# A change to a kernel

A Trainium2 kernel in Tile. Each change is traced through the code before it is run; then its result is given, and at the end why.

## The inputs

From the reference program:

~~~python
D_MODEL = 1024
BATCH = 1
SEQ = 512
DEPTH = 2
N_MIXERS = 2
N_REC_LAYERS = (DEPTH + 1) // 2
N_ATT_LAYERS = DEPTH // 2
EPS = 1e-6
D_RNN = D_MODEL
RG_BLOCKS = 4
RG_BW = D_RNN // RG_BLOCKS
CONV_W = 4
RG_C = 8.0
H_ATT = 16
D_QK = 64
D_V = 64
D_LAT = 128
H_IDX = 8
D_IDX = 64
TOPK_MAX = 256
Q_BLOCK = 128
ATT_SCALE = D_QK ** -0.5
IDX_W_SCALE = (H_IDX ** -0.5) * (D_IDX ** -0.5)
ATT_IN_SPLITS = [H_ATT * D_QK,
                 H_ATT * D_QK + D_LAT,
                 H_ATT * D_QK + D_LAT + H_IDX * D_IDX,
                 H_ATT * D_QK + D_LAT + H_IDX * D_IDX + D_IDX]
ATT_IN_DIM = ATT_IN_SPLITS[-1] + H_IDX
NUM_BUCKETS = 32
MAX_DISTANCE = 128
MAX_EXACT = NUM_BUCKETS // 2
D_FF = 4 * D_MODEL
kernel_name = "hybrid_rglru_dsa_sqrelu_trunk"
_drawn_inputs = setup_inputs
def setup_inputs(seed: int = 0) -> dict:
    key = jax.random.key(seed)
    ks = jax.random.split(key, 24)
    nr, na, L = N_REC_LAYERS, N_ATT_LAYERS, DEPTH
    f32 = jnp.float32
    def nrm(k, shape, scale):
        return jax.random.normal(k, shape, f32) * scale
    u = jax.random.uniform(ks[10], (nr, D_RNN), f32, 0.9, 0.999)
    return {
        "x": jax.random.normal(ks[0], (BATCH, SEQ, D_MODEL), f32),
        "norm_mix_g": 1.0 + nrm(ks[1], (L, D_MODEL), 0.02),
        "norm_mlp_g": 1.0 + nrm(ks[2], (L, D_MODEL), 0.02),
        "final_norm_g": 1.0 + nrm(ks[3], (D_MODEL,), 0.02),
        "rec_w_in": nrm(ks[4], (nr, D_MODEL, 2 * D_RNN), D_MODEL ** -0.5),
        "rec_conv_w": nrm(ks[5], (nr, CONV_W, D_RNN), CONV_W ** -0.5),
        "rec_conv_b": nrm(ks[6], (nr, D_RNN), 0.01),
        "rec_w_a": nrm(ks[7], (nr, RG_BLOCKS, RG_BW, RG_BW), RG_BW ** -0.5),
        "rec_b_a": nrm(ks[8], (nr, D_RNN), 0.01),
        "rec_w_x": nrm(ks[9], (nr, RG_BLOCKS, RG_BW, RG_BW), RG_BW ** -0.5),
        "rec_b_x": nrm(ks[11], (nr, D_RNN), 0.01),
        "rec_lambda": jnp.log(u) - jnp.log1p(-u),
        "rec_w_out": nrm(ks[12], (nr, D_RNN, D_MODEL), D_RNN ** -0.5),
        "att_w_in": nrm(ks[13], (na, D_MODEL, ATT_IN_DIM), D_MODEL ** -0.5),
        "att_kv_norm_g": 1.0 + nrm(ks[14], (na, D_LAT), 0.02),
        "att_w_uk": nrm(ks[15], (na, H_ATT, D_QK, D_LAT), D_LAT ** -0.5),
        "att_w_uv": nrm(ks[16], (na, H_ATT, D_LAT, D_V), D_LAT ** -0.5),
        "att_w_o": nrm(ks[17], (na, H_ATT * D_V, D_MODEL), (H_ATT * D_V) ** -0.5),
        "rel_bias": nrm(ks[18], (NUM_BUCKETS, H_ATT), 0.2),
        "mlp_w_up": nrm(ks[19], (L, D_MODEL, D_FF), D_MODEL ** -0.5),
        "mlp_w_down": nrm(ks[20], (L, D_FF, D_MODEL), D_FF ** -0.5),
    }
def setup_inputs(seed=0):
    import zlib
    import numpy as np
    out = dict(_drawn_inputs(seed))
    spreads = {}
    factors = {'norm_mix_g': 3.211,
     'final_norm_g': 2.981,
     'rec_conv_b': 2.992,
     'rec_b_a': 8.0,
     'rec_b_x': 8.0,
     'att_kv_norm_g': 8.0,
     'rel_bias': 3.512}
    for name, (base, spread) in spreads.items():
        noise = np.random.default_rng([zlib.crc32(name.encode()), seed]).standard_normal(out[name].shape)
        drawn = base * np.exp(spread * noise) if base else spread * noise
        out[name] = __import__('jax').numpy.asarray(drawn.astype(out[name].dtype))
    for name, factor in factors.items():
        out[name] = (out[name] * factor).astype(out[name].dtype)
    return out
~~~

## The kernel

This version passes the check below. Parts that the changes do not touch are left out, as marked.

~~~python
import math
from contextlib import ExitStack
import numpy as np
import concourse.bass as bass
import concourse.tile as tile
from concourse import mybir
from concourse.masks import make_identity
from concourse._compat import with_exitstack
F32 = mybir.dt.float32
F32R = mybir.dt.float32r
BF16 = mybir.dt.bfloat16
AF = mybir.ActivationFunctionType
ALU = mybir.AluOpType
P = 128
S = 512
D = 1024
KT = D // P
FF = 4096
NFF = FF // P
CH = 16
NH = 16
NPAIR = NH // 2
H_IDX = 8
D_IDX = 64
EPS = 1e-6
IDX_SCALE = (H_IDX ** -0.5) * (D_IDX ** -0.5)
NEG = -1.0e38
NEG_SCORE = -3.0e38
TOPK = 128
WR = 3
WH = 4
NB = 70
NWARM = 10
LO_POOL = {97, 98, 99, 101} | set(range(103, 117))
SCORE_POOL = {(1, 4), (1, 5), (1, 6), (2, 6), (2, 7)}
V_DVE = {(0, 1), (0, 2)}
ATT_HEAD = ("q q M q F p1 p1 q L3 q L1 L2 p1 q p2 p2 L0 p2 p1 k0 k1 p2 p1 p1 q A1 A0 v00 v01 p1 v02 n0 k2 n1 v03 q "
            "p2 p1 p1000")
ATT_LOOP = "KAa0Bk1b2xyzeGnfgm"
V_ITER = 6
WO_ITER = 4
BL = 2
TL = 2
VL = 1
PRM = {}
_off = 0
for _n, _w in (("g_mix0", 8), ("g_mlp0", 8), ("g_mix1", 8), ("g_mlp1", 8), ("g_fin", 8),
               ("conv_w", 32), ("conv_b", 8), ("b_a", 8), ("b_x", 8), ("lam", 8), ("kvg", 1)):
    PRM[_n] = (_off, _w)
    _off += _w
NPRM = _off
A_KIWI, A_QI, A_C, A_Q = 0, 1, 5, 6
def lin_units(w, kts, mts, lead=2):
    kts = list(kts)
    mts = list(mts)
    units = []
    ng = len(kts) // 8
    if lead:
        grp = mts[:lead]
        for g in range(ng - 1):
            for m in grp:
                units.append((w, [(k, m) for k in kts[g * 8:g * 8 + 8]]))
        last = kts[(ng - 1) * 8:]
        blocks = [(k, m) for m in grp for k in last[:6]]
        blocks += [(k, m) for k in last[6:] for m in grp]
        for i in range(lead):
            units.append((w, blocks[i * 8:i * 8 + 8]))
    for m in mts[lead:]:
        for g in range(ng):
            units.append((w, [(k, m) for k in kts[g * 8:g * 8 + 8]]))
    return units
def build_plan():
    plan = {}
    seq = []
    def add(name, units):
        plan[name] = (len(seq), units)
        seq.extend(units)
    add("xr0", [("w_in", [(k, m) for k in (2 * i, 2 * i + 1) for m in range(8, 12)]) for i in range(4)])
# ... lines 79 to 87 left out
    add("ga2", lin_units("w_in", range(8), range(2, 8), 0))
    add("w_out", lin_units("w_out", range(8), range(8), 3))
    for l in range(2):
        if l == 1:
            add("a_idx", lin_units("w_att", range(8), range(0, 5)))
            add("a_c", lin_units("w_att", range(8), [A_C], 0))
            add("uk", [("uk", [(0, j) for j in range(g * 8, g * 8 + 8)]) for g in range(2)])
            add("a_q", lin_units("w_att", range(8), range(A_Q, A_Q + 8), 0))
            add("uv", [("uv", [(0, j) for j in range(8)])])
            add("w_o", lin_units("w_o", range(8), range(8), 3))
        for c in range(2):
            add(f"up{l}{c}", lin_units(f"up{l}", range(8), range(c * CH, c * CH + CH), 2 if c == 0 else 0))
            add(f"dn{l}{c}", lin_units(f"dn{l}", range(c * CH, c * CH + CH), range(8), 2))
    return plan, seq
PLAN, SEQ = build_plan()
NU = len(SEQ)
@with_exitstack
def tile_trunk(ctx: ExitStack, tc: tile.TileContext, xT, wu, prm, bias, out):
    nc = tc.nc
    cpool = ctx.enter_context(tc.tile_pool(name="cpool", bufs=1))
    big = ctx.enter_context(tc.tile_pool(name="big", bufs=NB))
    wraw = ctx.enter_context(tc.tile_pool(name="wraw", bufs=WR))
    whl = ctx.enter_context(tc.tile_pool(name="whl", bufs=WH))
    small = ctx.enter_context(tc.tile_pool(name="small", bufs=4))
    psum = ctx.enter_context(tc.tile_pool(name="psum", bufs=8, space=bass.MemoryType.PSUM))
    cnt = [0]
    def bt(dt, name):
        cnt[0] += 1
        return big.tile([P, S], dt, tag="b", name=f"{name}_{cnt[0]}")
    def pt(name):
        cnt[0] += 1
        return psum.tile([P, S], F32, tag="ps", name=f"{name}_{cnt[0]}")
    def st(w, name):
        cnt[0] += 1
        return small.tile([P, w], F32, tag=f"s{w}", name=f"{name}_{cnt[0]}")
    warm = bt(BF16, "warm")
    nc.vector.memset(warm, 0.0)
    wps = pt("warm")
    for _ in range(NWARM):
        nc.tensor.matmul(wps, lhsT=warm[:, :P], rhs=warm, start=True, stop=True)
    x = [cpool.tile([P, S], F32, name=f"x{k}") for k in range(KT)]
    prm_sb = cpool.tile([P, NPRM], F32, name="prm_sb")
    nc.scalar.dma_start(prm_sb, prm)
    pre_raw = {}
    def pc(name, j):
        o = PRM[name][0] + j
        return prm_sb[:, o:o + 1]
    ident = cpool.tile([P, P], F32, name="ident")
    make_identity(nc, ident)
    ones = cpool.tile([P, P], F32, name="ones")
    nc.gpsimd.memset(ones, 1.0)
    ones_r = cpool.tile([P, P], F32R, name="ones_r")
    nc.vector.tensor_copy(ones_r, ones)
    inv_d = cpool.tile([P, 2], F32, name="inv_d")
    nc.gpsimd.memset(inv_d[:, 0:1], 1.0 / D)
    nc.gpsimd.memset(inv_d[:, 1:2], 1.0 / P)
    identb = cpool.tile([P, P], BF16, name="identb")
    nc.vector.tensor_copy(identb, ident)
    prepped = {}
    state = {"next": 0}
    def lo_engine(u):
        return nc.gpsimd if u in LO_POOL else nc.vector
    UK0 = PLAN["uk"][0]
    def load_raw(u):
        raw = wraw.tile([P, 1024], F32, tag="raw", name=f"raw_{u}")
        if u == 0:
            nc.sync.dma_start(raw[:, :S], wu[u][:, :S])
            nc.sync.dma_start(x[0], xT[:, 0])
            nc.sync.dma_start(raw[:, S:], wu[u][:, S:])
        else:
            nc.sync.dma_start(raw, wu[u])
        return raw
    def prep(u):
        raw = pre_raw.pop(u) if u in pre_raw else load_raw(u)
        if UK0 <= u < UK0 + 2:
            h = []
            l = []
            for j in range(2):
                hh = bt(F32R, "ukh")
                nc.scalar.copy(hh, raw[:, j * S:(j + 1) * S])
                ll = bt(F32R, "ukl")
                nc.gpsimd.tensor_sub(ll, raw[:, j * S:(j + 1) * S], hh)
                h.append(hh)
                l.append(ll)
            prepped[u] = (h, l)
            return
        wh = whl.tile([P, 1024], F32R, tag="wh", name=f"wh_{u}")
        wl = whl.tile([P, 1024], F32R, tag="wl", name=f"wl_{u}")
        for c in ((slice(0, S), slice(S, 2 * S)) if u == 0 else (slice(0, 2 * S),)):
            nc.scalar.copy(wh[:, c], raw[:, c])
            lo_engine(u).tensor_sub(wl[:, c], raw[:, c], wh[:, c])
        prepped[u] = (wh, wl)
    def prep_to(n):
        while state["next"] < min(n, NU):
            prep(state["next"])
            state["next"] += 1
        for u in range(state["next"], min(n + RA, NU)):
            if u not in pre_raw:
                pre_raw[u] = load_raw(u)
    LA = WH - 1
    RA = 1
    WO0 = PLAN["w_o"][0]
    def unit(u):
        n = u + 1 + LA
        if u < WO0:
            n = min(n, WO0)
        prep_to(n)
        return prepped.pop(u)
    def mm3(ps, wh, wl, xh, xl, first, last):
        nc.tensor.matmul(ps, lhsT=wh, rhs=xh, start=first, stop=False)
        nc.tensor.matmul(ps, lhsT=wh, rhs=xl, start=False, stop=False)
        nc.tensor.matmul(ps, lhsT=wl, rhs=xh, start=False, stop=last)
    class Phase:
        def __init__(self, name, xh, xl, k0=0):
            self.u, self.units = PLAN[name]
            self.xh, self.xl, self.k0 = xh, xl, k0
            self.i = 0
            self.total = {}
            for _, blocks in self.units:
                for _, m in blocks:
                    self.total[m] = self.total.get(m, 0) + 1
            self.seen = {}
            self.acc = {}
        def step(self):
            wh, wl = unit(self.u + self.i)
            done = []
            for b, (k, m) in enumerate(self.units[self.i][1]):
                if m not in self.acc:
                    self.acc[m] = pt("mm")
                    self.seen[m] = 0
                c = slice(b * P, (b + 1) * P)
                self.seen[m] += 1
                mm3(self.acc[m], wh[:, c], wl[:, c], self.xh[k - self.k0], self.xl[k - self.k0],
                    self.seen[m] == 1, self.seen[m] == self.total[m])
                if self.seen[m] == self.total[m]:
                    done.append((m, self.acc.pop(m)))
            self.i += 1
            return done
        def run(self, evac, hooks=None):
            for i in range(len(self.units)):
                for m, ps in self.step():
                    evac(m, ps)
                for fn in (hooks or {}).get(i, ()):
                    fn()
    def split(src, name, lo=None):
        h = bt(F32R, name + "h")
        nc.vector.tensor_copy(h, src)
        l = bt(F32R, name + "l")
        (lo or nc.vector).tensor_sub(l, src, h)
        return h, l
    class Norm:
        def __init__(self, g):
            self.g = g
            self.xh = [None] * KT
            self.xl = [None] * KT
            self.acc = None
        def feed(self, k):
            self.feed_split(k)
            self.feed_sq(k)
        def feed_split(self, k):
            if self.g is not None:
                h = bt(F32R, "xh")
                nc.scalar.activation(h, x[k], AF.Identity, scale=pc(self.g, k))
                l = bt(F32R, "xl")
                nc.vector.scalar_tensor_tensor(out=l, in0=x[k], scalar=pc(self.g, k), in1=h,
                                               op0=ALU.mult, op1=ALU.subtract)
                self.xh[k] = h
                self.xl[k] = l
        def feed_sq(self, k):
            sq = bt(F32, "sq")
            nc.scalar.square(sq, x[k])
            if self.acc is None:
                self.acc = sq
            else:
                nc.gpsimd.tensor_add(self.acc, self.acc, sq)
        def mean(self):
            return tok_mean([self.acc], 0)
    def tok_mean(accs, col, ts=range(4)):
        ps = pt("st")
        for t in ts:
            for i, acc in enumerate(accs):
                nc.tensor.matmul(ps[:, t:t + 1], lhsT=acc[:, t * P:(t + 1) * P],
                                 rhs=inv_d[:, col:col + 1], start=(i == 0), stop=(i == len(accs) - 1))
        return ps
    def rsqrt_tok(m, w=4):
        s = st(w, "sq")
        nc.scalar.sqrt(s, m)
        y = st(w, "y")
        nc.vector.reciprocal(y, s)
        t = st(w, "t")
        nc.vector.tensor_mul(t, y, y)
        nc.vector.scalar_tensor_tensor(out=t, in0=t, scalar=-0.5, in1=m, op0=ALU.mult, op1=ALU.mult)
        nc.vector.scalar_tensor_tensor(out=y, in0=t, scalar=1.5, in1=y, op0=ALU.add, op1=ALU.mult)
        return y
    def diag(y, act=False):
        yh = small.tile([P, 4], F32R, tag="yh", name=f"yh_{cnt[0]}", bufs=1)
# ... lines 284 to 299 left out
    def bcast(dg, name):
        ps = pt("bc")
        nc.tensor.matmul(ps, lhsT=ones_r, rhs=dg[0], start=True, stop=False)
        nc.tensor.matmul(ps, lhsT=ones_r, rhs=dg[1], start=False, stop=True)
        b = bt(F32, name)
        nc.scalar.copy(b, ps)
        return b
    def mean_eps(ps):
        m = st(4, "me")
        nc.vector.tensor_scalar(out=m, in0=ps[:, 0:4], scalar1=EPS, scalar2=None, op0=ALU.add)
        return m
# ... lines 311 to 331 left out
    def softplus_lam():
# ... lines 333 to 335 left out
        ab = st(8, "ab")
        nc.vector.tensor_max(ab, nl, lam)
        e = st(8, "e")
        nc.scalar.activation(e, ab, AF.Exp, scale=-1.0)
        den = st(8, "den")
        nc.vector.tensor_scalar(out=den, in0=e, scalar1=2.0, scalar2=None, op0=ALU.add)
        rden = small.tile([P, 8], F32, tag="rden", name="rden")
        nc.vector.reciprocal(rden, den)
        sv = small.tile([P, 8], F32, tag="sv", name="sv")
        nc.vector.tensor_mul(sv, e, rden)
        s2 = small.tile([P, 8], F32, tag="s2", name="s2")
        nc.vector.tensor_mul(s2, sv, sv)
        qv = small.tile([P, 8], F32, tag="qv", name="qv")
# ... lines 349 to 352 left out
        mx = small.tile([P, 8], F32, tag="mx", name="mx")
        nc.vector.tensor_scalar(out=mx, in0=nl, scalar1=0.0, scalar2=None, op0=ALU.max)
        c8 = cpool.tile([P, 8], F32, name="c8")
        nc.vector.scalar_tensor_tensor(out=c8, in0=qv, scalar=2.0, in1=mx, op0=ALU.mult, op1=ALU.add)
        nc.vector.tensor_scalar(out=c8, in0=c8, scalar1=8.0, scalar2=None, op0=ALU.mult)
        c8n = cpool.tile([P, 8], F32, name="c8n")
# ... lines 359 to 370 left out
        for mt, ps in items:
# ... lines 372 to 389 left out
    blk = {}
    def gates_mm(n):
        u0, _ = PLAN[f"g{n}"]
# ... lines 393 to 402 left out
        blk[n] = {"ps": prs}
# ... lines 404 to 415 left out
        blk[n] = {"r": rr, "i": ii}
    def gates_i(n):
        for mi in range(2):
            nc.vector.tensor_mul(blk[n]["i"][mi], blk[n]["i"][mi], xc[2 * n + mi])
# ... lines 420 to 432 left out
    def gates_s2(n):
        for a, th, a2 in blk[n]["a"]:
            nc.vector.scalar_tensor_tensor(out=th, in0=a2, scalar=1.0, in1=th, op0=ALU.add, op1=ALU.mult)
    def gates_s3(n):
        for mi in range(2):
            nc.scalar.sqrt(blk[n]["a"][mi][1], blk[n]["a"][mi][1])
    def gates_s4(n):
        for mi in range(2):
            m = 2 * n + mi
            a, th, _ = blk[n]["a"][mi]
            nc.vector.tensor_mul(th, th, blk[n]["i"][mi])
            h = bt(F32, "hs")
            nc.vector.tensor_tensor_scan(out=h, data0=a, data1=th, initial=0.0, op0=ALU.mult, op1=ALU.add)
            hs[m] = h
        blk.pop(n)
    GA = 0.044715
    GC = math.sqrt(2.0 / math.pi)
    gz = {}
    def ga_g(m, ps):
        g = bt(F32, "g")
        nc.vector.tensor_mul(g, ps, rbx["r"])
        gz[m] = [g, None]
    def ga_sq(m):
        z = bt(F32, "z")
        nc.scalar.square(z, gz[m][0])
        gz[m][1] = z
    def ga_z(m):
        g, z = gz[m]
        nc.vector.scalar_tensor_tensor(out=z, in0=z, scalar=1.0 / GA, in1=g, op0=ALU.add, op1=ALU.mult)
    def ga_tanh(m):
        z = gz[m][1]
        nc.scalar.activation(z, z, AF.Tanh, scale=GC * GA)
    def ga_gh(m):
        g = gz[m][0]
        nc.vector.scalar_tensor_tensor(out=g, in0=g, scalar=0.5, in1=hs[m], op0=ALU.mult, op1=ALU.mult)
    def ga_y(m):
        g, z = gz.pop(m)
        nc.vector.scalar_tensor_tensor(out=z, in0=z, scalar=1.0, in1=g, op0=ALU.add, op1=ALU.mult)
        yh[m] = bt(F32R, "yh")
        nc.scalar.copy(yh[m], z)
        gz[m] = z
    def ga_yl(m):
        yl[m] = bt(F32R, "yl")
        nc.vector.tensor_sub(yl[m], gz.pop(m), yh[m])
    def evs(d, fn):
        for m, ps in d:
            fn(m, ps)
    pst = pt("st")
    def sq_mm(k):
        for t in range(4):
            nc.tensor.matmul(pst[:, t:t + 1], lhsT=sqa[k][:, t * P:(t + 1) * P], rhs=inv_d[:, 0:1],
                             start=(k == 0 and t == 0), stop=(k == KT - 1 and t == 3))
    def ga_step(ph):
        evs(ph.step(), ga_g)
# ... lines 487 to 557 left out
    def residual(nx):
        def ev(m, ps):
            nc.vector.tensor_add(x[m], x[m], ps)
            nx.feed(m)
        return ev
    nx = Norm("g_mlp0")
    Phase("w_out", yh, yl).run(residual(nx))
    def mlp(l, nin, nout):
# ... lines 566 to 568 left out
        def ev_up(m, ps):
            t = bt(F32, "t")
            nc.scalar.activation(t, ps, AF.Relu)
            h = bt(F32R, "hh")
            nc.scalar.square(h, t)
            nc.gpsimd.tensor_mul(t, t, t)
            lo = bt(F32R, "hl")
            nc.vector.tensor_sub(lo, t, h)
            hh.append(h)
            hl.append(lo)
        def mk_dn(c):
            def ev_dn(m, ps):
                t = bt(F32, "t")
                nc.vector.tensor_mul(t, ps, r2[0])
                nc.vector.tensor_add(x[m], x[m], t)
                if c == 1:
                    nout.feed(m)
            return ev_dn
        box = {}
        def st0():
            h = bt(F32R, "ah")
            nc.scalar.copy(h, nin.acc)
            lo = bt(F32R, "al")
            nc.vector.tensor_sub(lo, nin.acc, h)
            box["a"] = (h, lo)
        def st1():
            ps = pt("bc")
            nc.tensor.matmul(ps, lhsT=ones_r, rhs=box["a"][0], start=True, stop=False)
            nc.tensor.matmul(ps, lhsT=ones_r, rhs=box["a"][1], start=False, stop=True)
            r = bt(F32, "r2B")
            nc.vector.tensor_scalar(out=r, in0=ps, scalar1=1.0 / D, scalar2=EPS, op0=ALU.mult, op1=ALU.add)
            nc.vector.reciprocal(r, r)
            r2.append(r)
        for c in range(2):
            hh.clear()
            hl.clear()
            Phase(f"up{l}{c}", nin.xh, nin.xl).run(ev_up, {2: [st0], 4: [st1]} if c == 0 else None)
            ph = Phase(f"dn{l}{c}", list(hh), list(hl), c * CH)
            if l == 0 or c == 0:
# ... lines 608 to 612 left out
    rq = small.tile([P, 4], F32, tag="rq", name="rq")
    rq2 = small.tile([P, 4], F32, tag="rq2", name="rq2")
    ab = {}
    def att_st0():
        m = mean_eps(nx2.mean())
        y = rsqrt_tok(m)
        nc.vector.reciprocal(rq2, m)
        nc.vector.tensor_copy(rq, y)
        ab["d"] = diag(y)
    def att_st1():
        ab["r"] = bcast(ab["d"], "rB1")
        ab["r8"] = bt(F32, "rB8")
        nc.scalar.mul(ab["r8"], ab["r"], 0.125)
    kih = bt(F32R, "kih")
    kil = bt(F32R, "kil")
    wt = cpool.tile([P, 4, 8], F32, name="wt")
    score = {}
    for t in (1, 2, 3):
        score[t] = bt(F32, "score")
        w = (t + 1) * P
        nc.gpsimd.memset(score[t][:, :w], 0.0)
        nc.gpsimd.affine_select(out=score[t][:, t * P:w], in_=score[t][:, t * P:w],
                                compare_op=ALU.is_ge, fill=NEG_SCORE, base=0,
                                pattern=[[-1, P]], channel_multiplier=1)
    mask = {t: cpool.tile([P, (t + 1) * P], BF16, name=f"mask{t}") for t in (1, 2, 3)}
    def idx_head(h, q):
        for t in (1, 2, 3):
            w = (t + 1) * P
            ps = pt("ix")
            lt = q[:, t * P:(t + 1) * P]
            nc.tensor.matmul(ps[:, :w], lhsT=lt, rhs=kih[:, :w], start=True, stop=False)
            nc.tensor.matmul(ps[:, :w], lhsT=lt, rhs=kil[:, :w], start=False, stop=True)
            rl = bt(F32, "rl")
            nc.scalar.activation(rl[:, :w], ps[:, :w], AF.Relu)
            if (t, h) in SCORE_POOL:
                nc.gpsimd.tensor_scalar(out=rl[:, :w], in0=rl[:, :w], scalar1=wt[:, t, h:h + 1], scalar2=1.0,
                                        op0=ALU.mult, op1=ALU.mult)
                nc.gpsimd.tensor_add(score[t][:, :w], score[t][:, :w], rl[:, :w])
            else:
                nc.vector.scalar_tensor_tensor(out=score[t][:, :w], in0=rl[:, :w], scalar=wt[:, t, h:h + 1],
                                               in1=score[t][:, :w], op0=ALU.mult, op1=ALU.add)
    def stack(src, qa, qb, lo):
        nc.scalar.copy(qa[0:64], src[0:64])
        nc.scalar.copy(qb[64:128], src[64:128])
        lo.tensor_sub(qa[64:128], src[0:64], qa[0:64])
        lo.tensor_sub(qb[0:64], src[64:128], qb[64:128])
    qi = {}
    def ev_idx(m, ps):
        if m == A_KIWI:
            ab["kiwi"] = ps
        else:
            qa = bt(F32R, "qia")
            qb = bt(F32R, "qib")
            stack(ps, qa, qb, nc.vector)
            qi[2 * (m - A_QI)] = qa
            qi[2 * (m - A_QI) + 1] = qb
    def ev_kiwi():
            ps = ab["kiwi"]
            rB = ab["r"]
            kf = bt(F32, "kf")
            nc.vector.tensor_mul(kf[0:64], ps[0:64], rB[0:64])
            nc.scalar.copy(kih[0:64], kf[0:64])
            nc.scalar.copy(kih[64:128], kf[0:64])
            nc.vector.tensor_sub(kil[0:64], kf[0:64], kih[0:64])
            nc.vector.tensor_sub(kil[64:128], kf[0:64], kih[0:64])
            raw = bt(F32, "kiwi")
            nc.scalar.copy(raw, ps)
            kw["raw"] = raw
    kw = {}
    def kiwi_w():
            raw = kw["raw"]
            pw = pt("pw")
            for t in range(4):
                nc.tensor.transpose(pw[:, t * P:(t + 1) * P], raw[:, t * P:(t + 1) * P], ident)
            for t in range(4):
                nc.vector.tensor_scalar(out=wt[:, t, :], in0=pw[:, t * P + 64:t * P + 72],
                                        scalar1=rq2[:, t:t + 1], scalar2=IDX_SCALE,
                                        op0=ALU.mult, op1=ALU.mult)
    wk = {}
    def topk_round(grp):
        m8 = {}
        src = {}
        for t in grp:
            w = (t + 1) * P
            m8[t] = st(8, "m8")
            src[t] = wk.get(t, score[t])
            nc.vector.max(out=m8[t], in_=src[t][:, :w])
        for t in grp:
            w = (t + 1) * P
            if t not in wk:
                wk[t] = bt(F32, "work")
            nc.vector.match_replace(out=wk[t][:, :w], in_to_replace=m8[t], in_values=src[t][:, :w],
                                    imm_value=NEG_SCORE)
    def topk_mask(t):
        w = (t + 1) * P
        nc.vector.tensor_tensor(out=wk[t][:, :w], in0=wk[t][:, :w], in1=score[t][:, :w], op=ALU.is_equal)
        nc.scalar.mul(mask[t][:, :w], wk[t][:, :w], NEG)
    def topk_steps():
        for i in range(TOPK // 8):
            topk_round((1, 3 - i % 2))
            yield
        topk_mask(1)
        for _ in range(TOPK // 16):
            topk_round((2, 3))
            yield
        topk_mask(2)
        topk_mask(3)
        yield
    tk = topk_steps()
    def pump(n):
        for _ in range(n):
            next(tk, None)
    cc = []
    cb = {}
    def ev_c(ps):
        sq = bt(F32, "csq")
        nc.scalar.square(sq, ps)
        cb["sq"] = sq
        cb["raw"] = bt(F32, "craw")
        nc.scalar.activation(cb["raw"], ps, AF.Identity, scale=pc("kvg", 0))
    def c_mean():
        pm = tok_mean([cb["sq"]], 1)
        v = st(4, "cv")
        nc.vector.tensor_mul(v, pm[:, 0:4], rq2)
        nc.vector.tensor_scalar(out=v, in0=v, scalar1=EPS, scalar2=None, op0=ALU.add)
        cb["y"] = rsqrt_tok(v)
        nc.vector.tensor_mul(cb["y"], cb["y"], rq)
        cb["d"] = diag(cb["y"], True)
    def c_fin():
        sB = bcast(cb["d"], "sB")
        cf = bt(F32, "cf")
        nc.gpsimd.tensor_mul(cf, cb["raw"], sB)
        h = bt(F32R, "ch")
        nc.scalar.copy(h, cf)
        l = bt(F32R, "cl")
        nc.gpsimd.tensor_sub(l, cf, h)
        cc.extend((h, l))
    def idx2(j):
        for h in (2 * j, 2 * j + 1):
            idx_head(h, qi.pop(h))
    Phase("a_idx", nx2.xh, nx2.xl).run(ev_idx, {
        0: [att_st0],
        1: [att_st1, ev_kiwi],
        2: [kiwi_w, lambda: idx2(0)],
        3: [lambda: idx2(1)],
        4: [lambda: idx2(2), lambda: idx2(3)],
    })
    pump(2)
    for m, ps in Phase("a_c", nx2.xh, nx2.xl).step():
        ev_c(ps)
    pump(4)
    ukh = []
    ukl = []
    for g in range(2):
        h, l = unit(UK0 + g)
        ukh += h
        ukl += l
    qs = []
    def ev_q(m, ps):
        qf = bt(F32, "qf")
        if qs:
            nc.vector.tensor_mul(qf, ps, ab["r8"])
        else:
            nc.scalar.copy(qf, ps)
            nc.gpsimd.tensor_mul(qf, qf, ab["r8"])
        qa = bt(F32R, "qa")
        qb = bt(F32R, "qb")
        stack(qf, qa, qb, nc.gpsimd)
        qs.append((qa, qb))
    vh = {}
    vl = {}
    vw = []
    def v_group(j, t):
        if not vw:
            vw.extend(unit(PLAN["uv"][0]))
        wh, wl = vw
        ps = pt("v")
        tc_ = slice(t * P, (t + 1) * P)
        jc = slice(j * S, (j + 1) * S)
        nc.tensor.matmul(ps, lhsT=cc[0][:, tc_], rhs=wh[:, jc], start=True, stop=False)
        nc.tensor.matmul(ps, lhsT=cc[1][:, tc_], rhs=wh[:, jc], start=False, stop=False)
        nc.tensor.matmul(ps, lhsT=cc[0][:, tc_], rhs=wl[:, jc], start=False, stop=True)
        vf = bt(F32, "vf")
        nc.scalar.copy(vf, ps)
        vh[t, j] = bt(F32R, "vh")
        nc.scalar.copy(vh[t, j], vf)
        vl[t, j] = bt(F32R, "vl")
        (nc.vector if (j, t) in V_DVE else nc.gpsimd).tensor_sub(vl[t, j], vf, vh[t, j])
    ph = Phase("a_q", nx2.xh, nx2.xl)
    kst = {}
    bts = {}
    def load_bias(h):
        b = bt(F32, "bias")
        nc.sync.dma_start(b, bias[:, h])
        nc.gpsimd.affine_select(out=b[:, 3 * P:], in_=b[:, 3 * P:], compare_op=ALU.is_ge, fill=NEG, base=0,
                                pattern=[[-1, P]], channel_multiplier=1)
        bts[h] = b
    kps = {}
    def k_head(h):
        c = slice((h % 4) * P, (h % 4) * P + P)
        ps = pt("k")
        mm3(ps, ukh[h // 4][:, c], ukl[h // 4][:, c], cc[0], cc[1], True, True)
        kps[h] = ps
    def k_ev(h):
        ps = kps.pop(h)
        kh = bt(F32R, "kh")
        nc.scalar.copy(kh, ps)
        kl = bt(F32R, "kl")
        nc.vector.tensor_sub(kl, ps, kh)
        kst[h] = (kh, kl)
    probs = {}
    stat = {}
    def qk(h, part):
        q = qs[h // 2][h % 2]
        kh, kl = kst[h]
        b = bts[h]
        if part == 0:
            sx = small.tile([P, 12], F32, tag="s12", name=f"stat_{h}", bufs=6)
            stat[h] = (sx[:, 0:4], sx[:, 4:8], sx[:, 8:12])
            base = pt("qk")
            sp = bt(F32, "pa")
            probs[h] = {0: sp[:, 0:P], 1: sp[:, P:3 * P]}
        else:
            kst.pop(h)
            bts.pop(h)
        rs, nm, _ = stat[h]
        todo = []
        for t in ((0, 1) if part == 0 else (2, 3)):
            w = (t + 1) * P
            n = max(256, w)
            pst = base[:, t * 256:t * 256 + n] if t < 2 else pt("qk")[:, :n]
            lt = q[:, t * P:(t + 1) * P]
            nc.tensor.matmul(pst, lhsT=lt, rhs=kh[:, :n], start=True, stop=False)
            nc.tensor.matmul(pst, lhsT=lt, rhs=kl[:, :n], start=False, stop=(t == 0))
            if t:
                nc.tensor.matmul(pst, lhsT=identb, rhs=mask[t][:, :n], start=False, stop=True)
            if part:
                probs[h][t] = bt(F32, "pb")[:, :w]
            todo.append((t, w, pst))
        todos[h, part] = (todo, b)
    todos = {}
    def qk_t(h, part):
        rs, nm, _ = stat[h]
        todo, b = todos[h, part]
        for t, w, pst in todo:
            bs = b[:, (3 - t) * P:(3 - t) * P + w]
            nc.vector.tensor_tensor_reduce(out=probs[h][t], in0=pst[:, :w], in1=bs, scale=-1.0, scalar=3.0e38,
                                           op0=ALU.add, op1=ALU.min, accum_out=nm[:, t:t + 1])
    def qk_e(h, part):
        rs, nm, _ = stat[h]
        todo, _ = todos.pop((h, part))
        for t, w, pst in todo:
            nc.scalar.activation(probs[h][t], probs[h][t], AF.Exp, bias=nm[:, t:t + 1], scale=-1.0,
                                 accum_out=rs[:, t:t + 1])
    def norm_p(h, part):
        rs, _, ri = stat[h]
        c = slice(2 * part, 2 * part + 2)
        nc.vector.reciprocal(ri[:, c], rs[:, c])
        for t in ((0, 1) if part == 0 else (2, 3)):
            nc.gpsimd.tensor_scalar(out=probs[h][t], in0=probs[h][t], scalar1=ri[:, t:t + 1], scalar2=1.0,
                                    op0=ALU.mult, op1=ALU.mult)
    pts = {}
    LAY = (((0, 0), (1, 0), (2, 0), (3, 0)),
           ((3, 3), (2, 2), (3, 2)),
           ((1, 1), (2, 1), (3, 1)))
    tps = {}
    def tr(h, i):
        lay = LAY[i]
        ps = pt("tr")
        z = (4 - len(lay)) * P
        for j, (t, s) in enumerate(lay):
            nc.tensor.transpose(ps[:, z + j * P:z + (j + 1) * P], probs[h][t][:, s * P:(s + 1) * P], ident)
        tps[h, i] = ps
    def tr_ev(h, i):
        ps = tps.pop((h, i))
        z = (4 - len(LAY[i])) * P
        th = bt(F32R, "pth")
        tl = bt(F32R, "ptl")
        if i == 1:
            nc.gpsimd.memset(th.bitcast(F32)[:, :z], 0.0)
            nc.gpsimd.memset(tl.bitcast(F32)[:, :z], 0.0)
        nc.scalar.copy(th[:, z:], ps[:, z:])
        nc.vector.tensor_sub(tl[:, z:], ps[:, z:], th[:, z:])
        pts.setdefault(h, []).append((th, tl))
    os_ = []
    def pv_head(h):
        p0, p1, p2 = pts.pop(h)
        j = h // 8
        c = slice((h // 2 % 4) * P, (h // 2 % 4) * P + P)
        ps = pt("o")
        items = ((0, p0, 0, 0), (1, p2, 128, 128), (3, p1, 0, 256), (2, p1, 256, 256))
        for i, (s, pp, mo, o) in enumerate(items):
            for n in range(3):
                nc.tensor.matmul(ps[:, o:], lhsT=(vl if n == 2 else vh)[s, j][:, c], rhs=pp[n % 2][:, mo:mo + S - o],
                                 start=(i == 0 and n == 0), stop=(i == 3 and n == 2))
        ops[h] = ps
    ops = {}
    def pv_ev(h):
        ps = ops.pop(h)
        if h % 2 == 0:
            os_.append((bt(F32R, "oh"), bt(F32R, "ol")))
        oh, ol = os_[h // 2]
        r = slice((h % 2) * 64, (h % 2) * 64 + 64)
        nc.scalar.copy(oh[r], ps[r])
        nc.vector.tensor_sub(ol[r], ps[r], oh[r])
    def q_step():
        for m, ps in ph.step():
            ev_q(m, ps)
    def k_full(h):
        k_head(h)
        k_ev(h)
    def a_full(h):
        qk(h, 0)
        qk_t(h, 0)
        qk_e(h, 0)
    for w in ATT_HEAD.split():
        if w[0] == "p":
            pump(int(w[1:]))
        elif w[0] == "k":
            k_full(int(w[1:]))
        elif w[0] == "A":
            a_full(int(w[1:]))
        elif w[0] == "n":
            norm_p(int(w[1:]), 0)
        elif w[0] == "M":
            c_mean()
        elif w[0] == "F":
            c_fin()
        elif w[0] == "L":
            load_bias(int(w[1:]))
        elif w[0] == "q":
            q_step()
        elif w[0] == "v":
            v_group(int(w[1]), int(w[2]))
    ACTS = {
        "K": (1, k_head), "k": (1, k_ev),
        "A": (0, lambda h: qk(h, 0)), "a": (0, lambda h: qk_t(h, 0)), "e": (0, lambda h: qk_e(h, 0)),
        "n": (0, lambda h: norm_p(h, 0)),
        "B": (-BL, lambda h: qk(h, 1)), "b": (-BL, lambda h: qk_t(h, 1)), "f": (-BL, lambda h: qk_e(h, 1)),
        "m": (-BL, lambda h: norm_p(h, 1)),
        "0": (-BL - TL, lambda h: tr(h, 0)), "1": (-BL - TL, lambda h: tr(h, 1)),
        "2": (-BL - TL, lambda h: tr(h, 2)),
        "x": (-BL - TL, lambda h: tr_ev(h, 0)), "y": (-BL - TL, lambda h: tr_ev(h, 1)),
        "z": (-BL - TL, lambda h: tr_ev(h, 2)),
        "G": (-BL - TL - VL, pv_head), "g": (-BL - TL - VL, pv_ev),
    }
    for i in range(2, NH + BL + TL + VL):
        if i + 2 < NH:
            load_bias(i + 2)
        if V_ITER <= i < V_ITER + 4:
            v_group(1, i - V_ITER)
        if i == WO_ITER:
            prep_to(WO0 + LA)
        for a in ATT_LOOP:
            d, fn = ACTS[a]
            if 0 <= i + d < NH and not (i + d < 2 and a in "Aaen") and not (i + d < 3 and a in "Kk"):
                fn(i + d)
    nx3 = Norm("g_mlp1")
    Phase("w_o", [a for a, _ in os_], [b for _, b in os_]).run(residual(nx3))
    gx = []
    class Final:
        def __init__(self):
            self.acc = None
        def feed(self, k):
            g = bt(F32, "gx")
            nc.gpsimd.tensor_scalar(out=g, in0=x[k], scalar1=pc("g_fin", k), scalar2=1.0,
                                    op0=ALU.mult, op1=ALU.mult)
            gx.append(g)
            sq = bt(F32, "sq")
            nc.scalar.square(sq, x[k])
            if self.acc is None:
                self.acc = sq
                dummy = st(4, "dummy")
                nc.scalar.sqrt(dummy[:, 0:1], ones[:, 0:1])
            else:
                nc.gpsimd.tensor_add(self.acc, self.acc, sq)
    nf = Final()
    ph, ev, r2 = mlp(1, nx3, nf)
    for _ in range(len(ph.units) - 2):
        for m, ps in ph.step():
            ev(m, ps)
    last = [(unit(ph.u + ph.i + j), ph.units[ph.i + j][1]) for j in range(2)]
    gl = bt(F32, "gx")
    gx.append(gl)
    sql = bt(F32, "sq")
    HS = S // 2
    for half in range(2):
        hc = slice(half * HS, (half + 1) * HS)
        ps = pt("mm")[:, :HS]
        n = 0
        for (wh, wl), blocks in last:
            for b, (k, _) in enumerate(blocks):
                c = slice(b * P, (b + 1) * P)
                n += 1
                mm3(ps, wh[:, c], wl[:, c], ph.xh[k - ph.k0][:, hc], ph.xl[k - ph.k0][:, hc], n == 1, n == 16)
        ts = (2 * half, 2 * half + 1)
        cs = slice(2 * half, 2 * half + 2)
        m0 = st(2, "me")
# ... lines 1011 to 1019 left out
        def out_tr(k):
            for t in ts:
                nc.tensor.transpose(tb[t, k // 4][:, (k % 4) * P:(k % 4 + 1) * P], gx[k][:, t * P:(t + 1) * P], ident)
# ... lines 1023 to 1038 left out
def _t5_bucket(n):
    n = max(int(n), 0)
    if n < 16:
        return n
    v = np.log(np.float32(n) / np.float32(16)) / np.float32(math.log(128 / 16)) * np.float32(16)
    return min(16 + int(v), 31)
def _pack(inp):
    f = np.float32
    mats = {}
    mats["w_in"] = inp["rec_w_in"][0]
    mats["w_out"] = inp["rec_w_out"][0]
    mats["w_o"] = inp["att_w_o"][0]
    aw = inp["att_w_in"][0]
    att = np.zeros((D, 14 * P), f)
    att[:, 0:64] = aw[:, 1664:1728]
    att[:, 64:72] = aw[:, 1728:1736]
# ... lines 1055 to 1062 left out
    wx = inp["rec_w_x"][0]
    uk = inp["att_w_uk"][0]
    uv = inp["att_w_uv"][0]
    wu = np.zeros((NU, P, 1024), f)
    for u, (w, blocks) in enumerate(SEQ):
        for b, (k, m) in enumerate(blocks):
            if w == "gates":
                src = (wa if m < 4 else wx)[k]
                mi, ki = (m % 4) // 2, m % 2
                blk = src[ki * P:(ki + 1) * P, mi * P:(mi + 1) * P]
            elif w == "uv":
                blk = np.concatenate([uv[2 * m], uv[2 * m + 1]], axis=1)
            elif w == "uk":
                blk = np.concatenate([uk[m].T, uk[m].T], axis=1)
            else:
                blk = mats[w][k * P:(k + 1) * P, m * P:(m + 1) * P]
            wu[u, :, b * P:(b + 1) * P] = blk
    prm = np.zeros((P, NPRM), f)
    def put(name, a):
        o, w = PRM[name]
        prm[:, o:o + w] = a
    def cols(v):
        return v.reshape(-1, P).T
# ... lines 1086 to 1095 left out
    put("kvg", cols(inp["att_kv_norm_g"][0]))
    bk = np.array([_t5_bucket(d) for d in range(S)])
    dist = np.clip(np.arange(P)[:, None] + 3 * P - np.arange(S)[None, :], 0, S - 1)
    bias = np.ascontiguousarray(inp["rel_bias"][bk[dist]].transpose(0, 2, 1))
    xT = np.ascontiguousarray(inp["x"][0].T.reshape(KT, P, S).transpose(1, 0, 2))
    return {"xT": xT, "wu": wu, "prm": prm, "bias": bias}
def kernel(**inputs):
    import concourse.bacc as _bacc
    from concourse.bass_utils import run_bass_kernel_spmd as _run
    nc = _bacc.Bacc("TRN2", target_bir_lowering=False, num_devices=1)
    packed = _pack({k: np.asarray(v) for k, v in inputs.items()})
    arrays, args = {}, []
    for name in ("xT", "wu", "prm", "bias"):
        a = np.ascontiguousarray(packed[name])
        arrays[f"in_{name}_dram"] = a
        args.append(nc.dram_tensor(f"in_{name}_dram", a.shape, mybir.dt.from_np(a.dtype), kind="ExternalInput").ap())
    args.append(nc.dram_tensor("out_0_dram", (S, D), F32, kind="ExternalOutput").ap())
    with tile.TileContext(nc) as tc:
        tile_trunk(tc, *args)
    r = _run(nc, [arrays], core_ids=[0])
# ... lines 1116 to 1118 left out
~~~

## The check

Each version is built for the chip and then run in the instruction-level simulator with its race detector on. The run must end, and the outputs must be finite and agree with the reference within bounds. A version can fail by a data race, a semaphore race, a deadlock, NaN or inf, wrong values, a read of memory that it has not written, or a refusal by the build. The simulator fills memory that was never written with NaN and refuses most reads of bytes that still belong to an earlier tile. Tile gives a tile its slot at its first write; tiles of one tag take their slots in the order in which the code first writes them, while other ready work may be reordered; a deadlock over slots is found when the kernel is built.

## Change 1, to the kernel above

~~~diff
--- before.py
+++ after.py
@@ -32,15 +32,15 @@
 NB = 70
 NWARM = 10
 LO_POOL = {97, 98, 99, 101} | set(range(103, 117))
-SCORE_POOL = {(1, 4), (1, 5), (1, 6), (2, 6), (2, 7)}
 V_DVE = {(0, 1), (0, 2)}
-ATT_HEAD = ("q q M q F p1 p1 q L3 q L1 L2 p1 q p2 p2 L0 p2 p1 k0 k1 p2 p1 p1 q A1 A0 v00 v01 p1 v02 n0 k2 n1 v03 q "
+ATT_HEAD = ("q q M q p1 q F p1 q L0 p1 q p2 p2 L1 p2 p1 k0 p2 p1 p1 q A0 v00 v01 p1 v02 n0 k1 v03 q "
             "p2 p1 p1000")
-ATT_LOOP = "KAa0Bk1b2xyzeGnfgm"
-V_ITER = 6
-WO_ITER = 4
-BL = 2
-TL = 2
+ATT_LOOP = ("K A a0 a1 T00 B k T01 X00 b0 b1 T02 X02 X01 f0 f1 e0 e1 G1 n0 g1 "
+            "T10 C c0 T11 X10 c1 h0 T12 X12 h1 X11 n1 m0 m1 G0 g0")
+V_ITER = 3
+WO_ITER = 2
+BL = 1
+TL = 1
 VL = 1
 PRM = {}
 _off = 0
@@ -91,7 +91,7 @@
         if l == 1:
             add("a_idx", lin_units("w_att", range(8), range(0, 5)))
             add("a_c", lin_units("w_att", range(8), [A_C], 0))
-            add("uk", [("uk", [(0, j) for j in range(g * 8, g * 8 + 8)]) for g in range(2)])
+            add("uk", [("uk", [(0, j) for j in range(8)])])
             add("a_q", lin_units("w_att", range(8), range(A_Q, A_Q + 8), 0))
             add("uv", [("uv", [(0, j) for j in range(8)])])
             add("w_o", lin_units("w_o", range(8), range(8), 3))
@@ -159,7 +159,7 @@
         return raw
     def prep(u):
         raw = pre_raw.pop(u) if u in pre_raw else load_raw(u)
-        if UK0 <= u < UK0 + 2:
+        if u == UK0:
             h = []
             l = []
             for j in range(2):
@@ -635,37 +635,32 @@
                                 compare_op=ALU.is_ge, fill=NEG_SCORE, base=0,
                                 pattern=[[-1, P]], channel_multiplier=1)
     mask = {t: cpool.tile([P, (t + 1) * P], BF16, name=f"mask{t}") for t in (1, 2, 3)}
-    def idx_head(h, q):
+    HR = (slice(0, 64), slice(64, 128))
+    def rows3(pss, w, lts, rts, last):
+        for n, (lt, rt) in enumerate(((lts[0], rts[0]), (lts[1], rts[0]), (lts[0], rts[1]))):
+            for e in range(2):
+                nc.tensor.matmul(pss[e], lhsT=lt[HR[e]], rhs=rt[HR[e], :w], start=(n == 0), stop=(last and n == 2),
+                                 tile_position=(64 * e, 0))
+    def idx_pair(j):
+        q = qi.pop(j)
         for t in (1, 2, 3):
             w = (t + 1) * P
-            ps = pt("ix")
-            lt = q[:, t * P:(t + 1) * P]
-            nc.tensor.matmul(ps[:, :w], lhsT=lt, rhs=kih[:, :w], start=True, stop=False)
-            nc.tensor.matmul(ps[:, :w], lhsT=lt, rhs=kil[:, :w], start=False, stop=True)
-            rl = bt(F32, "rl")
-            nc.scalar.activation(rl[:, :w], ps[:, :w], AF.Relu)
-            if (t, h) in SCORE_POOL:
-                nc.gpsimd.tensor_scalar(out=rl[:, :w], in0=rl[:, :w], scalar1=wt[:, t, h:h + 1], scalar2=1.0,
-                                        op0=ALU.mult, op1=ALU.mult)
-                nc.gpsimd.tensor_add(score[t][:, :w], score[t][:, :w], rl[:, :w])
-            else:
-                nc.vector.scalar_tensor_tensor(out=score[t][:, :w], in0=rl[:, :w], scalar=wt[:, t, h:h + 1],
+            pss = [pt("ix")[:, :w] for _ in range(2)]
+            rows3(pss, w, [a[:, t * P:(t + 1) * P] for a in q], (kih, kil), True)
+            for e in range(2):
+                nc.scalar.activation(pss[e], pss[e], AF.Relu)
+                nc.vector.scalar_tensor_tensor(out=score[t][:, :w], in0=pss[e], scalar=wt[:, t, 2 * j + e:2 * j + e + 1],
                                                in1=score[t][:, :w], op0=ALU.mult, op1=ALU.add)
-    def stack(src, qa, qb, lo):
-        nc.scalar.copy(qa[0:64], src[0:64])
-        nc.scalar.copy(qb[64:128], src[64:128])
-        lo.tensor_sub(qa[64:128], src[0:64], qa[0:64])
-        lo.tensor_sub(qb[0:64], src[64:128], qb[64:128])
     qi = {}
     def ev_idx(m, ps):
         if m == A_KIWI:
             ab["kiwi"] = ps
         else:
-            qa = bt(F32R, "qia")
-            qb = bt(F32R, "qib")
-            stack(ps, qa, qb, nc.vector)
-            qi[2 * (m - A_QI)] = qa
-            qi[2 * (m - A_QI) + 1] = qb
+            h = bt(F32R, "qih")
+            nc.scalar.copy(h, ps)
+            l = bt(F32R, "qil")
+            nc.vector.tensor_sub(l, ps, h)
+            qi[m - A_QI] = (h, l)
     def ev_kiwi():
             ps = ab["kiwi"]
             rB = ab["r"]
@@ -747,38 +742,27 @@
         l = bt(F32R, "cl")
         nc.gpsimd.tensor_sub(l, cf, h)
         cc.extend((h, l))
-    def idx2(j):
-        for h in (2 * j, 2 * j + 1):
-            idx_head(h, qi.pop(h))
     Phase("a_idx", nx2.xh, nx2.xl).run(ev_idx, {
         0: [att_st0],
         1: [att_st1, ev_kiwi],
-        2: [kiwi_w, lambda: idx2(0)],
-        3: [lambda: idx2(1)],
-        4: [lambda: idx2(2), lambda: idx2(3)],
+        2: [kiwi_w, lambda: idx_pair(0)],
+        3: [lambda: idx_pair(1)],
+        4: [lambda: idx_pair(2), lambda: idx_pair(3)],
     })
     pump(2)
     for m, ps in Phase("a_c", nx2.xh, nx2.xl).step():
         ev_c(ps)
     pump(4)
-    ukh = []
-    ukl = []
-    for g in range(2):
-        h, l = unit(UK0 + g)
-        ukh += h
-        ukl += l
+    ukh, ukl = unit(UK0)
     qs = []
     def ev_q(m, ps):
         qf = bt(F32, "qf")
-        if qs:
-            nc.vector.tensor_mul(qf, ps, ab["r8"])
-        else:
-            nc.scalar.copy(qf, ps)
-            nc.gpsimd.tensor_mul(qf, qf, ab["r8"])
-        qa = bt(F32R, "qa")
-        qb = bt(F32R, "qb")
-        stack(qf, qa, qb, nc.gpsimd)
-        qs.append((qa, qb))
+        nc.vector.tensor_mul(qf, ps, ab["r8"])
+        h = bt(F32R, "qh")
+        nc.scalar.copy(h, qf)
+        l = bt(F32R, "ql")
+        nc.gpsimd.tensor_sub(l, qf, h)
+        qs.append((h, l))
     vh = {}
     vl = {}
     vw = []
@@ -808,60 +792,58 @@
                                 pattern=[[-1, P]], channel_multiplier=1)
         bts[h] = b
     kps = {}
-    def k_head(h):
-        c = slice((h % 4) * P, (h % 4) * P + P)
+    def k_head(p):
+        c = slice((p % 4) * P, (p % 4) * P + P)
         ps = pt("k")
-        mm3(ps, ukh[h // 4][:, c], ukl[h // 4][:, c], cc[0], cc[1], True, True)
-        kps[h] = ps
-    def k_ev(h):
-        ps = kps.pop(h)
+        mm3(ps, ukh[p // 4][:, c], ukl[p // 4][:, c], cc[0], cc[1], True, True)
+        kps[p] = ps
+    def k_ev(p):
+        ps = kps.pop(p)
         kh = bt(F32R, "kh")
         nc.scalar.copy(kh, ps)
         kl = bt(F32R, "kl")
         nc.vector.tensor_sub(kl, ps, kh)
-        kst[h] = (kh, kl)
+        kst[p] = (kh, kl)
     probs = {}
     stat = {}
-    def qk(h, part):
-        q = qs[h // 2][h % 2]
-        kh, kl = kst[h]
-        b = bts[h]
+    def qk(p, part):
+        heads = (2 * p, 2 * p + 1)
+        k = kst[p]
         if part == 0:
-            sx = small.tile([P, 12], F32, tag="s12", name=f"stat_{h}", bufs=6)
-            stat[h] = (sx[:, 0:4], sx[:, 4:8], sx[:, 8:12])
-            base = pt("qk")
-            sp = bt(F32, "pa")
-            probs[h] = {0: sp[:, 0:P], 1: sp[:, P:3 * P]}
-        else:
-            kst.pop(h)
-            bts.pop(h)
-        rs, nm, _ = stat[h]
-        todo = []
-        for t in ((0, 1) if part == 0 else (2, 3)):
+            for h in heads:
+                sx = small.tile([P, 12], F32, tag="s12", name=f"stat_{h}", bufs=6)
+                stat[h] = (sx[:, 0:4], sx[:, 4:8], sx[:, 8:12])
+                sp = bt(F32, "pa")
+                probs[h] = {0: sp[:, 0:P], 1: sp[:, P:3 * P]}
+        base = [pt("qk") for _ in heads]
+        for t in PARTS[part]:
             w = (t + 1) * P
             n = max(256, w)
-            pst = base[:, t * 256:t * 256 + n] if t < 2 else pt("qk")[:, :n]
-            lt = q[:, t * P:(t + 1) * P]
-            nc.tensor.matmul(pst, lhsT=lt, rhs=kh[:, :n], start=True, stop=False)
-            nc.tensor.matmul(pst, lhsT=lt, rhs=kl[:, :n], start=False, stop=(t == 0))
-            if t:
-                nc.tensor.matmul(pst, lhsT=identb, rhs=mask[t][:, :n], start=False, stop=True)
-            if part:
-                probs[h][t] = bt(F32, "pb")[:, :w]
-            todo.append((t, w, pst))
-        todos[h, part] = (todo, b)
+            pss = [b[:, t * 256:t * 256 + n] if t < 2 else b[:, :n] for b in base]
+            rows3(pss, n, [a[:, t * P:(t + 1) * P] for a in qs[p]], k, t == 0)
+            for h, pst in zip(heads, pss):
+                if t:
+                    nc.tensor.matmul(pst, lhsT=identb, rhs=mask[t][:, :n], start=False, stop=True)
+                if part:
+                    probs[h][t] = bt(F32, "pb")[:, :w]
+                todos.setdefault((h, part), []).append((t, w, pst))
+        if part == 2:
+            kst.pop(p)
+            qs[p] = None
+    PARTS = ((0, 1), (2,), (3,))
     todos = {}
     def qk_t(h, part):
         rs, nm, _ = stat[h]
-        todo, b = todos[h, part]
-        for t, w, pst in todo:
+        b = bts[h]
+        for t, w, pst in todos[h, part]:
             bs = b[:, (3 - t) * P:(3 - t) * P + w]
             nc.vector.tensor_tensor_reduce(out=probs[h][t], in0=pst[:, :w], in1=bs, scale=-1.0, scalar=3.0e38,
                                            op0=ALU.add, op1=ALU.min, accum_out=nm[:, t:t + 1])
+        if part == 2:
+            bts.pop(h)
     def qk_e(h, part):
         rs, nm, _ = stat[h]
-        todo, _ = todos.pop((h, part))
-        for t, w, pst in todo:
+        for t, w, _ in todos.pop((h, part)):
             nc.scalar.activation(probs[h][t], probs[h][t], AF.Exp, bias=nm[:, t:t + 1], scale=-1.0,
                                  accum_out=rs[:, t:t + 1])
     def norm_p(h, part):
@@ -893,10 +875,10 @@
             nc.gpsimd.memset(tl.bitcast(F32)[:, :z], 0.0)
         nc.scalar.copy(th[:, z:], ps[:, z:])
         nc.vector.tensor_sub(tl[:, z:], ps[:, z:], th[:, z:])
-        pts.setdefault(h, []).append((th, tl))
+        pts[h, i] = (th, tl)
     os_ = []
     def pv_head(h):
-        p0, p1, p2 = pts.pop(h)
+        p0, p1, p2 = (pts.pop((h, i)) for i in range(3))
         j = h // 8
         c = slice((h // 2 % 4) * P, (h // 2 % 4) * P + P)
         ps = pt("o")
@@ -921,10 +903,12 @@
     def k_full(h):
         k_head(h)
         k_ev(h)
-    def a_full(h):
-        qk(h, 0)
-        qk_t(h, 0)
-        qk_e(h, 0)
+    def a_full(p):
+        qk(p, 0)
+        for h in (2 * p, 2 * p + 1):
+            qk_t(h, 0)
+        for h in (2 * p, 2 * p + 1):
+            qk_e(h, 0)
     for w in ATT_HEAD.split():
         if w[0] == "p":
             pump(int(w[1:]))
@@ -933,40 +917,48 @@
         elif w[0] == "A":
             a_full(int(w[1:]))
         elif w[0] == "n":
-            norm_p(int(w[1:]), 0)
+            for e in range(2):
+                norm_p(2 * int(w[1:]) + e, 0)
         elif w[0] == "M":
             c_mean()
         elif w[0] == "F":
             c_fin()
         elif w[0] == "L":
-            load_bias(int(w[1:]))
+            for e in range(2):
+                load_bias(2 * int(w[1:]) + e)
         elif w[0] == "q":
             q_step()
         elif w[0] == "v":
             v_group(int(w[1]), int(w[2]))
     ACTS = {
-        "K": (1, k_head), "k": (1, k_ev),
-        "A": (0, lambda h: qk(h, 0)), "a": (0, lambda h: qk_t(h, 0)), "e": (0, lambda h: qk_e(h, 0)),
-        "n": (0, lambda h: norm_p(h, 0)),
-        "B": (-BL, lambda h: qk(h, 1)), "b": (-BL, lambda h: qk_t(h, 1)), "f": (-BL, lambda h: qk_e(h, 1)),
-        "m": (-BL, lambda h: norm_p(h, 1)),
-        "0": (-BL - TL, lambda h: tr(h, 0)), "1": (-BL - TL, lambda h: tr(h, 1)),
-        "2": (-BL - TL, lambda h: tr(h, 2)),
-        "x": (-BL - TL, lambda h: tr_ev(h, 0)), "y": (-BL - TL, lambda h: tr_ev(h, 1)),
-        "z": (-BL - TL, lambda h: tr_ev(h, 2)),
-        "G": (-BL - TL - VL, pv_head), "g": (-BL - TL - VL, pv_ev),
+        "K": (1, 2, k_head), "k": (1, 2, k_ev),
+        "A": (0, 1, lambda p: qk(p, 0)), "a": (0, 1, lambda h: qk_t(h, 0)), "e": (0, 1, lambda h: qk_e(h, 0)),
+        "n": (0, 1, lambda h: norm_p(h, 0)),
+        "B": (-BL, 0, lambda p: qk(p, 1)), "b": (-BL, 0, lambda h: qk_t(h, 1)), "f": (-BL, 0, lambda h: qk_e(h, 1)),
+        "C": (-BL, 0, lambda p: qk(p, 2)), "c": (-BL, 0, lambda h: qk_t(h, 2)), "h": (-BL, 0, lambda h: qk_e(h, 2)),
+        "m": (-BL, 0, lambda h: norm_p(h, 1)),
+        "T": (-BL - TL, 0, tr), "X": (-BL - TL, 0, tr_ev),
+        "G0": (-BL - TL, 0, pv_head), "g0": (-BL - TL, 0, pv_ev),
+        "G1": (-BL - TL - VL, 0, pv_head), "g1": (-BL - TL - VL, 0, pv_ev),
     }
-    for i in range(2, NH + BL + TL + VL):
-        if i + 2 < NH:
-            load_bias(i + 2)
-        if V_ITER <= i < V_ITER + 4:
-            v_group(1, i - V_ITER)
+    for i in range(1, NPAIR + BL + TL + VL):
+        if i + 1 < NPAIR:
+            for e in range(2):
+                load_bias(2 * (i + 1) + e)
+        if V_ITER <= i < V_ITER + 2:
+            for t in range(2):
+                v_group(1, 2 * (i - V_ITER) + t)
         if i == WO_ITER:
             prep_to(WO0 + LA)
-        for a in ATT_LOOP:
-            d, fn = ACTS[a]
-            if 0 <= i + d < NH and not (i + d < 2 and a in "Aaen") and not (i + d < 3 and a in "Kk"):
-                fn(i + d)
+        for a in ATT_LOOP.split():
+            d, lo, fn = ACTS[a] if a in ACTS else ACTS[a[0]]
+            p = i + d
+            if not lo <= p < NPAIR:
+                continue
+            if len(a) == 1:
+                fn(p)
+            else:
+                fn(2 * p + int(a[1]), *map(int, a[2:]))
     nx3 = Norm("g_mlp1")
     Phase("w_o", [a for a, _ in os_], [b for _, b in os_]).run(residual(nx3))
     gx = []
@@ -1073,7 +1065,7 @@
             elif w == "uv":
                 blk = np.concatenate([uv[2 * m], uv[2 * m + 1]], axis=1)
             elif w == "uk":
-                blk = np.concatenate([uk[m].T, uk[m].T], axis=1)
+                blk = np.concatenate([uk[2 * m].T, uk[2 * m + 1].T], axis=1)
             else:
                 blk = mats[w][k * P:(k + 1) * P, m * P:(m + 1) * P]
             wu[u, :, b * P:(b + 1) * P] = blk
~~~

### Trace

1. Hunks in order.
- Constants: `SCORE_POOL` goes; `ATT_HEAD` and `ATT_LOOP` are rewritten, the latter as words; `V_ITER=3`, `WO_ITER=2`, `BL=TL=1`.
- `build_plan`: `uk` becomes one unit, so `NU` falls by one and later units shift.
- `prep`: the uk case is now `u == UK0`.
- `idx_head`/`stack` become `HR`, `rows3`, `idx_pair`: K=64 matmuls with `tile_position=(64*e, 0)`, and Relu in place in PSUM.
- `ev_idx`, `ev_q`: plain hi/lo pairs (tag "b").
- `k_head`, `k_ev`, `qk`: indexed by pair; parts are `(0,1)`, `(2,)`, `(3,)`.
- `tr_ev`, `pv_head`: `pts` keyed `(h, i)`.
- `a_full`, `ACTS` and the main loop: per pair.
- `_pack`: uk blocks hold two heads.

2. Plan and packing. Block m of uk is `[uk[2m].T, uk[2m+1].T]`, 128 x 128, for m = 0..7: 1024 columns. `prep` fills two hi and two lo tiles of 512 columns, and `ukh, ukl = unit(UK0)` gives lists of 2. `k_head(p)` takes `ukh[p // 4]` and columns `(p % 4) * P`: p=0 → tile 0 column 0; p=5 → tile 1 column 128; p=7 → tile 1 column 384. Output rows 0:64 are head 2p, rows 64:128 head 2p+1. Q columns had that same split, since the old `stack` took `src[0:64]` as the even head. `LO_POOL` numbers now hit shifted units, but either engine does an SBUF subtraction there. The names and values agree.

3. Does `rows3` compute the same product? For e=1, lhsT is rows 64:128 of q and rhs is rows 64:128 of k. In the index case `kih[64:128]` and `kil[64:128]` are both written in `ev_kiwi` from `kf[0:64]`, so both halves hold the key. The terms are hi·hi, lo·hi, hi·lo. The dropped lo·lo is the same term that `mm3` drops elsewhere. The weight column `2 * j + e` equals the old head number. No factor is lost.

4. Can the row tiles collide in PSUM? The Trainium skill's PSUM page says writes from different row tiles into one bank × quadrant collide. `pss` for e=0 and e=1 come from separate `pt` calls, hence separate banks. In part 0 each `base[e]` holds t=0 at columns 0:256 and t=1 at 256:512, always from row tile e. The t=0 group finishes its three matmuls before t=1's `start` clears the bits, and clearing leaves data. The mask matmul has K=128 and covers the same rows as the tile that wrote its bank before, so it is not a disjoint tile running alongside; TensorE matmuls also complete in program order. Operand starts 0 and 64 match the given positions.

5. Operands. `nc.scalar.activation(pss[e], pss[e], AF.Relu)` reads and writes PSUM in fp32, legal for ScalarE. The following `scalar_tensor_tensor` has one PSUM input, with score and wt in SBUF. GpSimd gets only `qf` and `h`, in SBUF. `ev_q` on VectorE has one PSUM input, `ps`.

6. Index hooks. a_idx has five units; unit 1 finishes m=0 and 1, units 2, 3, 4 finish m=2, 3, 4. `idx_pair(0)` after step 2 has `qi[0]`, with `kiwi_w` just before it; `idx_pair(1)` has `qi[1]`; pairs 2 and 3 follow m=4.

7. Head order. Eight `q` words cover a_q. Does A0 read `mask[1]` too early? Pumps before A0: 2+4, then 1+1+1+2+2+2+1+2+1+1 = 14, so 20. `topk_mask(1)` runs on the 17th `next`. Masks 2 and 3 are finished by `p1000`, before any B. L0 and L1 load biases 0..3; k0 and k1 follow F, which fills `cc`. v00 calls `unit` for uv when seven q are done; the live whl units are then AQ7 and uv.

8. Loop by hand, i = 1..10. i=1: K p=2, A p=1 with a, e, n for heads 2 and 3, B and C p=0; T, G skipped. Pair 0's part 0 came from the head. i=2: T/X/G0 on pair 0, heads 0 and 1; `os_` gets entry 0. i=3: G1 on head 1, whose X words ran at i=2; `g1` uses `os_[0]`. i=9: T, X, G0 on pair 7. i=10: G1 on head 15. Word lookup: "G0" and "G1" are found whole, "T02" falls to "T" and calls `tr(2p, 2)`; "h1" calls `qk_e(h, 2)`. m follows f and h, so both columns 2:4 of `rs` are written. Biases: pair i+1 at i, up to 7 at i=6. `v_group(1, 0..3)` at i=3, 4, while head 8 is first needed at i=6. `qs[p]`, `kst` go only in part 2, and `bts` in `qk_t` part 2.

9. Slots of "b", 70. At the last q: norms 16, r8 1, score/work 4, uk 4, cc 2, q 16 plus qf, bias 4, k 4, v 8, pa 2: 62. In the loop, i=1 starts at 40 and ends at 44. i=2 frees uk's first half at K p=3 and ends at 48. i=3: +2 bias, +4 v, A +2, B +2, k +2, X00 +2 gives 62; T02 frees 3, X02 and X01 add 4: 63; the end is 52. i=4 begins with v +4 and peaks at 67; i=5 likewise, 67. At i=6 G1 frees v's first half, and the last K frees cc and uk. Nothing exceeds 70.

10. Other slots. PSUM: K 1, A 3, back to 1 after a1; T00 and B give 4; X and b drain them; G1, T10, C peak at 3. Maximum 4 of 8. s12: pairs i and i-1, 4 of 6. whl: at i=2 uv plus three w_o units is 4 of 4; the fourth w_o unit is asked for in Phase w_o, after v_group (1,3) at i=4 was the last reader of uv. No cycle is found.

11. Read before write: `pts[h, 1]` has its zero columns from the memset; pst columns to n are all written; `probs[h][2]` and `[3]` are allocated in their own parts and filled by qk_t. `PARTS` is bound before the first call of `qk`.

12. Weighing. No fault was found. The riskiest new access is the pair of K=64 matmuls in `rows3`, closed by `base = [pt("qk") for _ in heads]` and `pss = [pt("ix")[:, :w] for _ in range(2)]`, which give each row tile its own bank. Remaining doubt is whether the build takes F32R row tiles, on which the Trainium skill states no prohibition, and the slot margin of 3. The forecast is a pass.

Verdict before the run: it passes the check (chance of passing: 84 in 100).

### Result

The version passed the check.

## Why change 1 passed

A near version read memory that it had not written, or went out of bounds:

~~~text
RuntimeError: Attempt to read data for sbuf tensor pth_629_5039 (id: 844) accessed memory that's potentially conflicting with
  - xl_403_3832 (line 116, id: 624)
~~~

From that version to this one:

~~~diff
--- before.py
+++ after.py
@@ -34,8 +34,8 @@
 LO_POOL = {97, 98, 99, 101} | set(range(103, 117))
 V_DVE = {(0, 1), (0, 2)}
-ATT_HEAD = ("q q M q F p1 p1 q q L0 p1 q p2 p2 L1 p2 p1 k0 p2 p1 p1 q A0 v00 v01 p1 v02 n0 k1 v03 q "
+ATT_HEAD = ("q q M q p1 q F p1 q L0 p1 q p2 p2 L1 p2 p1 k0 p2 p1 p1 q A0 v00 v01 p1 v02 n0 k1 v03 q "
             "p2 p1 p1000")
-ATT_LOOP = ("K A a0 a1 T00 B k T01 b0 b1 T02 X00 X02 X01 e0 e1 G1 n0 n1 f0 f1 g1 "
-            "T10 C c0 c1 T11 T12 X10 X12 X11 h0 h1 G0 m0 m1 g0")
+ATT_LOOP = ("K A a0 a1 T00 B k T01 X00 b0 b1 T02 X02 X01 f0 f1 e0 e1 G1 n0 g1 "
+            "T10 C c0 T11 X10 c1 h0 T12 X12 h1 X11 n1 m0 m1 G0 g0")
 V_ITER = 3
 WO_ITER = 2
@@ -876,8 +876,8 @@
         nc.scalar.copy(th[:, z:], ps[:, z:])
         nc.vector.tensor_sub(tl[:, z:], ps[:, z:], th[:, z:])
-        pts.setdefault(h, []).append((th, tl))
+        pts[h, i] = (th, tl)
     os_ = []
     def pv_head(h):
-        p0, p1, p2 = pts.pop(h)
+        p0, p1, p2 = (pts.pop((h, i)) for i in range(3))
         j = h // 8
         c = slice((h // 2 % 4) * P, (h // 2 % 4) * P + P)
~~~

The easiest place to break is the order of the transposed tiles. `ATT_LOOP` now evacuates `X00 X02 X01` and `X10 X12 X11`, so layout 2 comes before layout 1, while `pv_head` unpacks `p0, p1, p2` by layout. Both the key `pts[h, i] = (th, tl)` and the lookup `pts.pop((h, i)) for i in range(3)` keep that right.

Only `if i == 1:` zeroes columns 0:128. Layout 2 leaves its columns 0:128 unwritten, and it is safe because item `(1, p2, 128, 128)` starts at column 128. Item `(3, p1, 0, 256)` reads columns 0:256 of `p1`.

The near version appended to a list in the order 0, 2, 1, so `p1` was the layout 2 tile. The matmul then read its unwritten first 128 columns, in a slot that an earlier `xl` tile had held. The message names exactly that: a read of `pth_629_5039` conflicting with `xl_403_3832`. That the reader is this item is likely, as the message does not name the instruction. The old kernel appended too, but its loop ran `x`, `y`, `z` in the order 0, 1, 2. The rule comes from the message and the check: the simulator refuses most reads of a tile's unwritten bytes that still belong to an earlier tile.

The trace in hindsight. The forecast was right. The recounts hold: 20 pumps before A0, 62 slots at the last q, 67 at i=4 and i=5, loop i = 1 to 10.

Step 11 came nearest: "`pts[h, 1]` has its zero columns from the memset". It did not set the X order, 0, 2, 1, against the unpacking, and step 12 named the `rows3` banks as the riskiest access instead. The pass settles for the checker both open doubts, F32R row tiles at K=64 and the margin of 3 slots. It does not settle F32R row tiles at K=64 for the chip (not run).

To carry over. When a change reorders the steps that fill a per-head collection, check whether the reader picks by position or by key, and which of the tiles has columns that only one branch zeroes.
